# A change to a kernel

A Trainium2 kernel in Tile. Each change is traced through the code before it is run; then its result is given, and at the end why.

## The inputs

From the reference program:

~~~python
D_MODEL = 1024
BATCH = 1
SEQ = 256
DEPTH = 2
GRID_W = 64
N_GROUPS = 4
GROUP_W = D_MODEL // N_GROUPS
NA_HEADS = 4
NA_HEAD_DIM = GROUP_W // NA_HEADS
WIN_H = 8
WIN_W = 16
RWKV_HEADS = 4
RWKV_HEAD_DIM = GROUP_W // RWKV_HEADS
DECAY_LORA = 32
AAA_LORA = 32
GATE_LORA = 64
LN_X_EPS = 64e-5
POOL_GROUPS = 4
POOL_CH = GROUP_W // POOL_GROUPS
POOL_WINDOWS = (2, 4, 8, 16)
CONV_K = 3
FFN_DIM = 7 * D_MODEL // 2
N_EXPERTS = 8
TOP_K = 2
EXPERT_FFN = 7 * D_MODEL // 2
MOE_BLOCK = 256
N_DENSE = (DEPTH + 1) // 2
N_MOE = DEPTH // 2
RMS_EPS = 1e-6
RW_SHIFT_W = 3 * GROUP_W + DECAY_LORA + AAA_LORA
IN_W = 3 * GROUP_W + RW_SHIFT_W + GATE_LORA + GROUP_W + 3 * GROUP_W
kernel_name = 'hybrid_parallel_groups_encoder'
_drawn_inputs = setup_inputs
def setup_inputs(seed: int = 0) -> dict:
    key = jax.random.key(seed)
    keys = iter(jax.random.split(key, 32))
    def nrm(shape, std):
        return std * jax.random.normal(next(keys), shape, jnp.float32)
    def unif(shape, lo, hi):
        return jax.random.uniform(next(keys), shape, jnp.float32, lo, hi)
    G, L = GROUP_W, DEPTH
    return {
        'x': nrm((BATCH, SEQ, D_MODEL), 1.0),
        'c': nrm((BATCH, D_MODEL), 1.0),
        'ada_w': nrm((L, D_MODEL, 6 * D_MODEL), 0.5 * D_MODEL ** -0.5),
        'ada_b': nrm((L, 6 * D_MODEL), 0.02),
        'norm_g': 1.0 + nrm((L, 4, D_MODEL), 0.05),
        'w_in': nrm((L, D_MODEL, IN_W), D_MODEL ** -0.5),
        'w_out': nrm((L, N_GROUPS * G, D_MODEL), (N_GROUPS * G) ** -0.5),
        'na_rpb': nrm((L, NA_HEADS, 2 * WIN_H - 1, 2 * WIN_W - 1), 0.05),
        'rw_mu': unif((L, 2, RW_SHIFT_W), 0.0, 1.0),
        'rw_w0': unif((L, 2, G), -6.0, -1.0),
        'rw_w2': nrm((L, 2, DECAY_LORA, G), 0.5 * DECAY_LORA ** -0.5),
        'rw_a0': nrm((L, 2, G), 0.1),
        'rw_a2': nrm((L, 2, AAA_LORA, G), 0.5 * AAA_LORA ** -0.5),
        'rw_k_k': 0.85 + nrm((L, G), 0.05),
        'rw_k_a': 1.0 + nrm((L, G), 0.05),
        'rw_r_k': nrm((L, RWKV_HEADS, RWKV_HEAD_DIM), 0.1),
        'rw_lnx_w': 1.0 + nrm((L, G), 0.05),
        'rw_lnx_b': nrm((L, G), 0.02),
        'rw_g2': nrm((L, GATE_LORA, G), GATE_LORA ** -0.5),
        'pool_w': nrm((L, POOL_GROUPS, POOL_CH, POOL_CH), POOL_CH ** -0.5),
        'pool_scale': 1.0 + nrm((L, G), 0.1),
        'conv_w': nrm((L, CONV_K, G), CONV_K ** -0.5),
        'ffn_w1': nrm((N_DENSE, D_MODEL, FFN_DIM), D_MODEL ** -0.5),
        'ffn_w3': nrm((N_DENSE, D_MODEL, FFN_DIM), D_MODEL ** -0.5),
        'ffn_w2': nrm((N_DENSE, FFN_DIM, D_MODEL), FFN_DIM ** -0.5),
        'router_w': nrm((N_MOE, D_MODEL, N_EXPERTS), D_MODEL ** -0.5),
        'moe_w1': nrm((N_MOE, N_EXPERTS, D_MODEL, EXPERT_FFN), D_MODEL ** -0.5),
        'moe_w3': nrm((N_MOE, N_EXPERTS, D_MODEL, EXPERT_FFN), D_MODEL ** -0.5),
        'moe_w2': nrm((N_MOE, N_EXPERTS, EXPERT_FFN, D_MODEL), EXPERT_FFN ** -0.5),
    }
def setup_inputs(seed=0):
    import zlib
    import numpy as np
    out = dict(_drawn_inputs(seed))
    spreads = {}
    factors = {'na_rpb': 5.584, 'rw_w2': 4.566, 'rw_a0': 2.911, 'rw_lnx_w': 3.311, 'rw_lnx_b': 8.0}
    for name, (base, spread) in spreads.items():
        noise = np.random.default_rng([zlib.crc32(name.encode()), seed]).standard_normal(out[name].shape)
        drawn = base * np.exp(spread * noise) if base else spread * noise
        out[name] = __import__('jax').numpy.asarray(drawn.astype(out[name].dtype))
    for name, factor in factors.items():
        out[name] = (out[name] * factor).astype(out[name].dtype)
    return out
~~~

## The kernel

This version passes the check below. Parts that the changes do not touch are left out, as marked.

~~~python
from contextlib import ExitStack
import numpy as np
import concourse.bass as bass
import concourse.tile as tile
from concourse import mybir
from concourse._compat import with_exitstack
F32 = mybir.dt.float32
F32R = mybir.dt.float32r
U8 = mybir.dt.uint8
I32 = mybir.dt.int32
BF = mybir.dt.bfloat16
U32 = mybir.dt.uint32
AF = mybir.ActivationFunctionType
OP = mybir.AluOpType
AX = mybir.AxisListType
PSUM = bass.MemoryType.PSUM
T = 256
D = 1024
KB = D // 128
RMS_EPS = 1e-6
LN_X_EPS = 64e-5
DECAY = -0.6065306597126334
NE = 8
FFN_IT = 14
CAP = 96
NG = CAP // 32
SUP = (256, 256, 256, 128)
NCH = 42
NOV = 5
GB = 2
BATCH = 4
WINDOWS = (2, 4, 8, 16)
SH_M, SC_M, GT_M, SH_F, SC_F, GT_F = range(6)
_PC = [("mu", 14), ("w0", 4), ("a0", 4), ("kk", 2), ("ka", 2), ("rk", 2), ("lnw", 2), ("lnb", 2),
       ("ps", 2), ("cw", 6), ("ng", 32), ("ab", 48)]
PCO = {}
# ... lines 37 to 40 left out
NPC = _o
_CST = [("ident", 128), ("i2", 64), ("bones", 128), ("bones64", 128), ("m1s", 128), ("m1i", 128), ("m3", 128),
        ("iota", 128), ("it8", 8), ("tris", 128),
        ("slot", NG), ("ones", 128)]
CSO = {}
# ... lines 46 to 49 left out
NCST = _o
NLV = 5
NSLOT = 36
NHALF = 38
MRAW = 11
FV = (2, 4, 3)
ORDER = (('zzzzqaqaqaqrcrcrcrp00010a101a01f010f10p101a01a010f10c101a01f010f101a01p010a10f101f01a010a10f101a01fg'
# ... lines 57 to 59 left out
SWITCH = (99, 99)
FSTART = 1
HK = 3
HOLD = (1, 4)
HADA = 16
LATE = (3,)
XNA = (0,)
APARTS = (1, 1, 2, 2)
XPOS = 1
# ... lines 69 to 103 left out
        sb, tb = s[:, None] // b, t[None] // b
# ... lines 105 to 109 left out
def kernel_body(ctx, tc, x, cc, cst, cst2, msk, ada, pcol, lora, poolw, rpb, win, winl, wout,
# ... lines 111 to 113 left out
    per = ctx.enter_context(tc.tile_pool(name="per", bufs=1))
    wp = ctx.enter_context(tc.tile_pool(name="wp", bufs=2))
    psum = ctx.enter_context(tc.tile_pool(name="psum", bufs=4, space=PSUM))
    def pa(name="pa"):
        return psum.tile([128, 512], F32, name=name, tag="A", bufs=4)
    def pb(name="pb"):
        return psum.tile([128, 512], F32, name=name, tag="B", bufs=4)
    cs = per.tile([128, NCST], F32, name="cs")
    mk = per.tile([128, (NLV + 1) * 128], U8, name="mk")
    xr = per.tile([128, 2, D], F32, name="xr")
    row2 = per.tile([128, 2 * D], F32, name="row2")
    cB, gtB = row2[:, 0:D], row2[:, D:2 * D]
    pcs = [per.tile([128, NPC], F32, name=f"pcs{l}") for l in range(2)]
    mods = [per.tile([128, 6, KB], F32, name=f"mods{l}") for l in range(2)]
    gcol = [per.tile([128, 4, KB], F32, name=f"gcol{l}") for l in range(2)]
    epsc = per.tile([128, 3], F32, name="epsc")
    rt = per.tile([128, KB * NE + 128], F32, name="rt")
    identr = per.tile([128, 128], F32R, name="identr")
    trisb = per.tile([128, 128], BF, name="trisb")
    onesb = per.tile([128, 128], BF, name="onesb")
# ... lines 134 to 138 left out
    def C(n):
        o, w = CSO[n]
        return cs[:, o:o + w]
    ident = C("ident")
    def P(l, n, i=0, w=1):
        return pcs[l][:, PCO[n] + i:PCO[n] + i + w]
    def mm(o, a, b, start=True, stop=True):
        pe.matmul(o, a, b, start=start, stop=stop)
    def mm3(o, ah, al, bh, bl, start, stop):
        pe.matmul(o, ah, bh, start=start, stop=False)
        pe.matmul(o, ah, bl, start=False, stop=False)
        pe.matmul(o, al, bh, start=False, stop=stop)
    NOSYNC = mybir.DependencyInfo(mybir.DependencyClass.NoSync, mybir.DependencyReason.DATA)
    hold = {"free": 0, "n": 0, "ada": 0, "act": None, "dve": None}
    def hold_from(free, n, a, d):
        hold.update(free=free, n=n, ada=HADA, act=a, dve=d)
    def held(a_ops, d_ops):
        if hold["free"] > 0:
            hold["free"] -= 1
        elif hold["n"] > 0:
            hold["n"] -= 1
            for ops, by in ((a_ops, hold["act"]), (d_ops, hold["dve"])):
                for i in ops if by is not None else ():
                    tc.add_manual_dep(i.ins, by.ins.name, NOSYNC, reason="behind the nearer work")
    NR, NH = 3, 2
    xw = {"pool": None, "r": 0, "h": 0, "nr": 0, "nh": 0, "front": iter(())}
    def slot(kind, base, extra, tag, dt, name, width):
        if xw["pool"] is not None and xw[kind] % (base + extra) >= base:
            return xw["pool"].tile([128, width], dt, name=name, tag="x" + tag, bufs=extra)
        return wp.tile([128, width], dt, name=name, tag=tag, bufs=base)
    def raw_chunk(src, w=2048, parts=1):
        raw = next(xw["front"], None)
        if raw is None:
            xw["r"] += 1
            raw = slot("r", NR, xw["nr"], "raw", F32, "raw", 2048)
        for q in range(parts):
            c = slice(q * w // parts, (q + 1) * w // parts)
            nc.sync.dma_start(raw[:, c], src[:, c])
        return raw
# ... lines 178 to 190 left out
        def pieces(ts):
            def piece(j, n):
                h = j * 2 // n
                j -= h * n // 2
                return ts[h][:, j * 2048 // n:(j + 1) * 2048 // n]
            return piece
        return pieces(his), pieces(los)
    def extra(st, nr, nh):
        xw.update(pool=st.enter_context(tc.tile_pool(name="xw", bufs=1, reuse_waits="tile")), r=0, h=0, nr=nr, nh=nh)
        st.callback(lambda: xw.update(pool=None))
    def split(hi, lo, src):
        act.activation(hi, src, AF.Copy)
        dve.tensor_sub(lo, src, hi.bitcast(F32))
    def bcast_col(dst, col, mk_=None):
        for hf in range(2):
            p = (mk_ or pb)("bc")
            for j in range(4):
                mm(p[:, j * 128:(j + 1) * 128],
                   col[:, 4 * hf + j:4 * hf + j + 1].to_broadcast([128, 128]), ident)
            act.activation(dst[:, hf * 512:(hf + 1) * 512], p, AF.Copy)
    def ada_chunk(l, v, ch, parts=1):
        raw = raw_chunk(ada[l, v, ch], parts=parts)
        js = slice(2 * ch, 2 * ch + 2)
        for j in range(2):
            k = 2 * ch + j
            w = raw[:, j * D:(j + 1) * D]
            r = dve.tensor_tensor_reduce(w, w, cB, scale=1.0, scalar=P(l, "ab", v * KB + k), op0=OP.mult, op1=OP.add,
                                         accum_out=mods[l][:, v, k:k + 1])
            if hold["ada"] > 0:
                hold["ada"] -= 1
                tc.add_manual_dep(r.ins, hold["dve"].ins.name, NOSYNC, reason="behind the nearer work")
        if v in (SC_M, SC_F):
            w = 0 if v == SC_M else 2
            dve.scalar_tensor_tensor(gcol[l][:, w, js], mods[l][:, v, js], 1.0, P(l, "ng", w * KB + 2 * ch, 2),
                                     op0=OP.add, op1=OP.mult)
        if v in (GT_M, GT_F):
            w = 1 if v == GT_M else 3
            dve.tensor_mul(gcol[l][:, w, js], mods[l][:, v, js], P(l, "ng", w * KB + 2 * ch, 2))
    def ada_vec(l, v):
        for ch in range(4):
            ada_chunk(l, v, ch)
    pin = {"last": None, "pl": None}
    def use_lnexp():
        pl = act.preload_act_table_set("natural_log_exp_and_others")
        if pin["last"] is not None:
            tc.add_manual_dep(pl.ins, pin["last"].ins.name, NOSYNC, reason="table set after its last user")
        pin["pl"] = pl
    def after_pl(i):
        if pin["pl"] is not None:
            tc.add_manual_dep(i.ins, pin["pl"].ins.name, NOSYNC, reason="table set before its first user")
            pin["pl"] = None
        return i
    def other_set(i):
        pin["last"] = i
    def rsqrt_of(dst, src, scale, eps):
        after_pl(act.activation(dst, src, AF.Ln, scale=scale, bias=eps))
        act.activation(dst, dst, AF.Exp, scale=-0.5)
    def rstd_of(parts):
        rs = per.tile([128, 2], F32, name="rs", tag="rs", bufs=2)
        ss = per.tile([128, 2, 2], F32, name="ss", tag="ss", bufs=2)
        for tb in range(2):
            for i, ap in enumerate(parts[tb]):
                j = per.tile([128, 512], BF, name="junk", tag="junk", bufs=2)
                act.activation(j, ap, AF.Square, accum_out=ss[:, tb, i:i + 1])
            r = rs[:, tb:tb + 1]
            dve.tensor_add(r, ss[:, tb, 0:1], ss[:, tb, 1:2])
            rsqrt_of(r, r, 1.0 / D, epsc[:, 0:1])
        return rs
    HALF = [slice(0, 512), slice(512, 1024)]
    def x_halves():
        return [[xr[:, tb, h] for h in HALF] for tb in range(2)]
    def h_transposed(l, w, v_sh, al):
        HH, HL = [], []
        rs = rstd_of(x_halves())
        xn = [[None, None] for _ in range(2)]
        for tb in range(2):
            for i in range(2):
                xn[tb][i] = al("xn").rearrange("p a b -> p (a b)")
                if l + w in XNA:
                    act.activation(xn[tb][i], xr[:, tb, HALF[i]], AF.Copy, scale=rs[:, tb:tb + 1])
                else:
                    dve.tensor_scalar(xn[tb][i], xr[:, tb, HALF[i]], rs[:, tb:tb + 1], None, op0=OP.mult)
        for k2 in range(KB // 2):
            p = pb("ht").rearrange("p (j t) -> p j t", j=2)
            for j in range(2):
                k = 2 * k2 + j
                for tb in range(2):
                    pe.transpose(p[:, j, tb * 128:(tb + 1) * 128],
                                 xn[tb][k // 4][:, (k % 4) * 128:(k % 4 + 1) * 128], ident)
            hf = al("hf")
            for j in range(2):
                k = 2 * k2 + j
                a = act.activation(hf[:, j, :], p[:, j, :], AF.Identity, scale=gcol[l][:, w, k:k + 1],
                                   bias=mods[l][:, v_sh, k:k + 1])
            hh, hl = al("hhi", F32R), al("hlo", F32R)
            dve.tensor_copy(hh, hf)
            d = dve.tensor_sub(hl, hf, hh.bitcast(F32))
            if k2 == HK:
                hold_from(*HOLD, a, d)
            HH.append(hh)
            HL.append(hl)
        return HH, HL
    def v4(ap):
        return ap.rearrange("p (n f) -> p n f", n=4)
    def residual(ys, dst=None):
        rs = rstd_of(ys)
        for tb in range(2):
            for i, y in enumerate(ys[tb]):
                dve.tensor_mul(y, y, gtB[:, HALF[i]])
            for i, y in enumerate(ys[tb]):
                xh = xr[:, tb, HALF[i]]
                dve.scalar_tensor_tensor(xh, y, rs[:, tb:tb + 1], xh, op0=OP.mult, op1=OP.add)
                if dst is not None:
                    (nc.sync, act)[i].dma_start(dst[:, tb, HALF[i]], xh)
    def mixer(l, fillers):
        with ExitStack() as st:
            mp = st.enter_context(tc.tile_pool(name=f"mix{l}", bufs=1, reuse_waits="tile"))
            def slot_(name, dt=F32):
                return mp.tile([128, 512], dt, name=name, tag="s", bufs=NSLOT)
            def et(name, dt=F32):
                return slot_(name, dt).rearrange("p (e t) -> p e t", e=2)
            def n8(name):
                return slot_(name).rearrange("p (n f) -> p n f", n=8)
            def half(name):
                return mp.tile([128, 256], F32, name=name, tag="h", bufs=NHALF).rearrange("p (n f) -> p n f", n=4)
            HS = [slice(0, 64), slice(64, 128)]
            def mmh(o, a, b, start=True, stop=True):
                for h in HS:
                    mm(o[h], a[h], b[h], start, stop)
            lr = mp.tile([128, 5, T], F32, name="lr")
            pw = mp.tile([128, 2, 128], F32, name="pw")
            c2 = mp.tile([128, 2, 512], F32, name="c2")
            zr = mp.tile([128, 7, T + 2], F32, name="zr")
            omu = mp.tile([128, 14], F32, name="omu")
            hw0 = mp.tile([128, 4], F32, name="hw0")
            ha0 = mp.tile([128, 4], F32, name="ha0")
            oka = mp.tile([128, 2], F32, name="oka")
            pool.memset(zr[:, :, 0:1], 0.0)
            pool.memset(zr[:, :, T + 1:T + 2], 0.0)
            dve.tensor_scalar(omu, P(l, "mu", 0, 14), -1.0, 1.0, op0=OP.mult, op1=OP.add)
            dve.tensor_scalar(hw0, P(l, "w0", 0, 4), 0.5, None, op0=OP.mult)
            dve.tensor_scalar(ha0, P(l, "a0", 0, 4), 0.5, None, op0=OP.mult)
            dve.tensor_scalar(oka, P(l, "ka", 0, 2), -1.0, 1.0, op0=OP.mult, op1=OP.add)
            if l == 1:
                bcast_col(gtB, gcol[l][:, 1, :])
            hh, hl = h_transposed(l, 0, SH_M, et)
            def z_pair(ci, mk_, nb=2):
                if nb == 1:
                    hi, lo = chunk(winl[l], 1024)
                else:
                    hi, lo = chunk(win[l, ci])
                p = mk_("z").rearrange("p (b t) -> p b t", b=2)
                for b in range(nb):
                    for k in range(KB):
                        mm3(p[:, b, :], hi(b * KB + k, 16), lo(b * KB + k, 16), hh[k // 2][:, k % 2, :],
                            hl[k // 2][:, k % 2, :], k == 0, k == KB - 1)
                return p
            def shifted(b, e):
                return zr[:, b, 0:T] if e == 0 else zr[:, b, 2:T + 2]
            def cur(b):
                return zr[:, b, 1:T + 1]
            p = z_pair(0, pb, nb=1)
            act.activation(zr[:, 6, 1:T + 1], p[:, 0, :], AF.Copy)
            lin = mp.tile([128, 2, T], F32, name="lin")
            for e in range(2):
                act.activation(lin[:, e, :], cur(6), AF.Identity, scale=omu[:, e * 7 + 6:e * 7 + 7])
                dve.scalar_tensor_tensor(lin[:, e, :], shifted(6, e), P(l, "mu", e * 7 + 6), lin[:, e, :],
                                         op0=OP.mult, op1=OP.add)
                act.activation(lin[0:32, e, :], lin[0:32, e, :], AF.Tanh)
            act.activation(lin[64:128, 0, :], lin[64:128, 0, :], AF.Tanh, scale=0.5)
            dve.tensor_scalar(lin[64:128, 0, :], lin[64:128, 0, :], 0.5, 0.5, op0=OP.mult, op1=OP.add)
            def z_rwkv(i):
                p = z_pair(i, pb)
                act.activation(zr[:, 2 * i:2 * i + 2, 1:T + 1], p, AF.Copy)
            st_r = {}
            def zmix(b, name):
                z = et(name)
                for e in range(2):
                    act.activation(z[:, e, :], cur(b), AF.Identity, scale=omu[:, e * 7 + b:e * 7 + b + 1])
                    dve.scalar_tensor_tensor(z[:, e, :], shifted(b, e), P(l, "mu", e * 7 + b), z[:, e, :],
                                             op0=OP.mult, op1=OP.add)
                return z
            lora_ = {}
            def rw_lora(hp):
                ch = slice(hp * 128, (hp + 1) * 128)
                pw_ = pb("lw").rearrange("p (e t) -> p e t", e=2)
                pa_ = pb("la").rearrange("p (e t) -> p e t", e=2)
                ld = et("ld")
                av = et("av")
                for e in range(2):
                    mm(pw_[:, e, :], lr[:, e, ch], lin[:, e, :])
                    mm(pa_[:, e, :], lr[:, 2 + e, ch], lin[:, e, :])
                    i = 2 * e + hp
                    act.activation(ld[:, e, :], pw_[:, e, :], AF.Tanh, scale=0.5, bias=hw0[:, i:i + 1])
                    other_set(act.activation(av[:, e, :], pa_[:, e, :], AF.Tanh, scale=0.5, bias=ha0[:, i:i + 1]))
                dve.tensor_scalar(ld, ld, 0.5 * DECAY, 0.5 * DECAY, op0=OP.mult, op1=OP.add)
                dve.tensor_scalar(av, av, 0.5, 0.5, op0=OP.mult, op1=OP.add)
                lora_[hp] = (ld, av)
            def rw_prep(hp):
                ld, av = lora_[hp]
                zk = zmix(2 + hp, "zdk")
                sq = et("sq")
                act.activation(sq, zk, AF.Square, scale=P(l, "kk", hp))
                pss = pb("ss")
                mm(pss, C("bones"), sq.rearrange("p e t -> p (e t)"))
                iv = et("iv")
                dve.tensor_scalar(iv.rearrange("p e t -> p (e t)"), pss, 1e-12, None, op0=OP.max)
                after_pl(act.activation(iv, iv, AF.Ln))
                act.activation(iv, iv, AF.Exp, scale=-0.5)
                yield
                lc = et("lc")
                rst = c2[:, 0, :].rearrange("p (e t) -> p e t", e=2)
                dve.tensor_tensor_scan(lc[:, 0, :], rst[:, 0, :], ld[:, 0, :], 0.0, op0=OP.mult, op1=OP.add)
                dve.tensor_tensor_scan(lc[:, 1, ::-1], rst[:, 1, ::-1], ld[:, 1, ::-1], 0.0,
                                       op0=OP.mult, op1=OP.add)
                eX = et("eX")
                dve.tensor_sub(eX, lc, ld)
                act.activation(eX, eX, AF.Exp)
                eP = et("eP")
                act.activation(eP, lc, AF.Exp)
                eN = et("eN")
                act.activation(eN, lc, AF.Exp, scale=-1.0)
                yield
                kn = et("kn")
                dve.scalar_tensor_tensor(kn, zk, P(l, "kk", hp), iv, op0=OP.mult, op1=OP.mult)
                kf = et("kf")
                dve.tensor_scalar(kf, av, P(l, "ka", hp), oka[:, hp:hp + 1], op0=OP.mult, op1=OP.add)
                dve.tensor_mul(kf, kf, zk)
                zq = zmix(hp, "zdr")
                ar = [slot_("ar").rearrange("p (c m t) -> p c m t", c=4, m=2) for _ in range(2)]
                def c4(ap):
                    return ap.rearrange("p e (c t) -> p e c t", c=4)
                for e in range(2):
                    dve.scalar_tensor_tensor(ar[e][:, :, 0, :], c4(kn)[:, e], -1.0, c4(eX)[:, e],
                                             op0=OP.mult, op1=OP.mult)
                    dve.tensor_mul(ar[e][:, :, 1, :], c4(zq)[:, e], c4(eP)[:, e])
                dve.tensor_mul(kn, kn, av)
                bc = et("bc")
                dve.tensor_mul(bc, kn, eN)
                dve.tensor_mul(kf, kf, eN)
# ... lines 431 to 437 left out
            m3 = C("m3").rearrange("p (e t) -> p e t", e=2)
            def b4(ap):
                return ap.to_broadcast([128, 4] + list(ap.shape[2:]))
            bk = {}
            def rw_core(hp):
                R = st_r[hp]
# ... lines 444 to 447 left out
                def pq(name):
                    return bk[hp](name)[:, 0:256].rearrange("p (n f) -> p n f", n=4)
# ... lines 450 to 502 left out
                for i in range(4):
                    for e in range(2):
                        c = i if e == 0 else 3 - i
                        pu = pq("u")
                        mmh(pu[:, 0], ak[e][:, c], sV[e][:, c], True, i == 0)
                        if i:
                            mmh(pu[:, 0], ar[e][:, c, 0], Sb[e][:, c], False, True)
                        t_ = mp.tile([128, 64], F32, name="tU", tag="tU", bufs=4)
                        dve.tensor_copy(t_, pu[:, 0])
                        mmh(pu[:, 1], X[e][:, c], t_)
                        dve.tensor_copy(Ub[e][:, c], pu[:, 1])
                        if i < 3:
                            tc_ = c * 64 + (63 if e == 0 else 0)
                            dec = R["eP"][:, e, tc_:tc_ + 1]
                            if i:
                                sd = mp.tile([128, 64], F32, name="sd", tag="sd", bufs=4)
                                act.activation(sd, Sb[e][:, c], AF.Copy, scale=dec)
                            mmh(pu[:, 2], sK[e][:, c], sV[e][:, c], True, False)
                            mmh(pu[:, 2], sB[e][:, c], Ub[e][:, c], False, True)
                            cn = c + 1 if e == 0 else c - 1
                            if i:
                                dve.scalar_tensor_tensor(Sb[e][:, cn], pu[:, 2], dec, sd, op0=OP.mult, op1=OP.add)
                            else:
                                dve.tensor_scalar(Sb[e][:, cn], pu[:, 2], dec, None, op0=OP.mult)
                        yield
                yp = bk[hp]("y")
                for c in (1, 2, 0, 3):
                    seq = []
                    for e in range(2):
                        n = 4 * e + c
                        seq.append((sV[e][:, c], ark[:, n, :]))
                        seq.append((Ub[e][:, c], arb[:, n, :]))
                        if c != (0 if e == 0 else 3):
                            seq.append((Sb[e][:, c], ar[e][:, c, 1, :]))
                    for j, (a, b) in enumerate(seq):
                        mmh(yp[:, c * 64:(c + 1) * 64], a, b, j == 0, j == len(seq) - 1)
                yb = et("yb")
                act.activation(yb[:, 0, :], yp[:, 0:T], AF.Copy)
                yield
                y = yb[:, 0, :]
                p = bk[hp]("gm")
                mm(p[:, 0:T], C("bones64"), y)
                dve.tensor_sub(y, y, p[:, 0:T])
                sq = yb[:, 1, :]
                act.activation(sq, y, AF.Square)
                mm(p[:, T:2 * T], C("bones64"), sq)
                act.activation(sq, p[:, T:2 * T], AF.Ln, bias=epsc[:, 1:2])
                act.activation(sq, sq, AF.Exp, scale=-0.5)
                bn = et("bn")
                dve.scalar_tensor_tensor(bn[:, 0, :], cur(hp), P(l, "rk", hp), cur(2 + hp),
                                         op0=OP.mult, op1=OP.mult)
                p = bk[hp]("bo")
                mm(p[:, 0:T], C("bones"), bn[:, 0, :])
                mm(p[:, T:2 * T], lr[:, 4, hp * 128:(hp + 1) * 128], lin[:, 0, :])
                dve.tensor_mul(bn[:, 1, :], p[:, 0:T], cur(4 + hp))
                yield
                dve.tensor_mul(y, y, sq)
                dve.tensor_scalar(y, y, P(l, "lnw", hp), P(l, "lnb", hp), op0=OP.mult, op1=OP.add)
                dve.tensor_add(y, y, bn[:, 1, :])
                dve.tensor_mul(yrw[:, hp, :], y, p[:, T:2 * T])
                yield
            ya = {}
            late = []
            def out_proj(ci, y, first, last, half=None):
                bs = (0, 1) if half is None else (half,)
                yh, yl = et("yhi", F32R), et("ylo", F32R)
                for i in (bs if half is not None else (slice(0, 2),)):
                    split(yh[:, i], yl[:, i], y[:, i])
                if first:
                    for tb in range(2):
                        for hf in range(2):
                            ya[tb, hf] = pa(f"ya{tb}{hf}")
                if half is None:
                    hi, lo = chunk(wout[l, ci])
                else:
                    hi, lo = chunk(wout[l, ci][:, half * D:(half + 1) * D], D)
                def block(tb):
                    ts = slice(tb * 128, (tb + 1) * 128)
                    for hf in range(2):
                        for j, b in enumerate(bs):
                            i = 2 * j + hf
                            mm3(ya[tb, hf], yh[:, b, ts], yl[:, b, ts], hi(i, 4), lo(i, 4),
                                first and j == 0, last and b == 1)
                block(0)
                yield
                late.append(lambda: block(1))
                if ci not in LATE:
                    late.pop()()
                    yield
                if last:
                    for f in late:
                        f()
                    late.clear()
                    yield
            Y = {}
            def attention():
                p = z_pair(3, pa)
                qt = et("qt")
                act.activation(qt, p, AF.Copy, scale=0.125)
                yield
                kt = et("kt")
                p = z_pair(4, pa)
# ... lines 605 to 618 left out
                for qb in range(2):
                    qs = slice(qb * 128, (qb + 1) * 128)
                    sm = mp.tile([128, 2, 4], F32, name="sm", tag="sm", bufs=2)
                    yn = slot_("yn").rearrange("p (z t) -> p z t", z=2)[:, 0]
                    po = v4(pa("pv"))
                    for hp in range(2):
# ... lines 625 to 628 left out
                        for h in range(2):
                            mm(ps[h][:, 0:T], qt[HS[h], hp, qs], kt[HS[h], hp, :])
                        for h in range(2):
                            dve.tensor_add(s[:, h, :], ps[h][:, 0:T], bi[:, h, :])
                        dve.tensor_reduce(sm[:, 0, 2 * hp:2 * hp + 2], s, axis=AX.X, op=OP.max, negate=True)
                        for h in range(2):
                            i = 2 * hp + h
                            act.activation(s[:, h, :], s[:, h, :], AF.Exp, bias=sm[:, 0, i:i + 1],
                                           accum_out=sm[:, 1, i:i + 1])
                        yield
                        pT = pa("pT").rearrange("p (h k q) -> p h k q", h=2, k=2)
# ... lines 640 to 644 left out
                        for h in range(2):
                            i = 2 * hp + h
                            for k in range(2):
                                mm(po[:, i, HS[h]], pt[:, h, k, :], vn[:, k, hp * 128 + 64 * h:hp * 128 + 64 * h + 64],
                                   k == 0, k == 1)
                        yield
# ... lines 651 to 661 left out
            def wide(name):
                return mp.tile([128, 2, T + 32], F32, name=name, tag="wide", bufs=3)
            def pooling():
                PD = 16
# ... lines 666 to 676 left out
                for g, w in enumerate(WINDOWS):
                    dst = sa if g % 2 == 0 else sb
                    b0 = 0 if g < 2 else 1
                    n -= w // 2
                    dve.tensor_add(dst[:, b0:, 0:n], src[:, b0:, 0:n], src[:, b0:, w // 2:w // 2 + n])
# ... lines 682 to 690 left out
                for b in range(2):
                    mm(p[:, b, :], pw[:, b, :], d[:, b, :])
                    act.activation(y[:, b, :], p[:, b, :], AF.Identity, scale=P(l, "ps", b))
                yield
            def conv():
# ... lines 696 to 711 left out
                for b in range(2):
                    act.activation(y[:, b, :], pr[:, b, 0:T], AF.Identity, scale=P(l, "cw", b))
                    for k in (1, 2):
                        dve.scalar_tensor_tensor(y[:, b, :], pr[:, b, k:k + T], P(l, "cw", 2 * k + b), y[:, b, :],
                                                 op0=OP.mult, op1=OP.add)
                dve.tensor_mul(y, y, b_)
                yield
            yrw = et("yrw")
            def fill(n):
                for _ in range(n):
                    if fillers:
                        fillers.pop(0)()
                        yield
            def outs():
                yield from out_proj(0, Y["a"], True, False)
                yield from out_proj(1, Y["c"], False, False)
                yield from out_proj(2, Y["d"], False, False)
            def front():
                nc.sync.dma_start(lr, lora[l])
                z_rwkv(1)
                if l == 0:
# ... lines 733 to 753 left out
            def gate_row():
                if l == 0:
                    bcast_col(gtB, gcol[l][:, 1, :])
                yield
            parts = {"z": front(), "q": rw_prep(0), "0": rw_core(0), "a": attention(), "p": pooling(), "c": conv(),
                     "f": fill(99), "g": gate_row(), "r": rw_prep(1), "1": rw_core(1), "o": outs(),
                     "O": out_proj(3, yrw, False, False, 0)}
            needs = {"q": "z", "0": "q", "1": "r", "r": "z", "o": "apc", "O": "0", "g": "f" if l == 0 else ""}
            bk.update({0: pb, 1: pa})
            seen = {k: 0 for k in parts}
            def step(k):
# ... lines 765 to 767 left out
                if not seen[k]:
                    for j in needs.get(k, ""):
                        if j == "f":
                            while seen["f"] < 4:
                                step("f")
                        else:
                            while parts[j] is not None:
                                step(j)
# ... lines 776 to 788 left out
    def ffn_layer(l, fillers):
        with ExitStack() as st:
            extra(st, 4, 2)
            fp = st.enter_context(tc.tile_pool(name="ffn", bufs=2, reuse_waits="tile"))
            hal = lambda n, dt=F32: fp.tile([128, 2, T], dt, name=n, tag=n, bufs=2 if n == "hf" else 4)
# ... lines 794 to 796 left out
            def up(it):
# ... lines 798 to 806 left out
                sg = fp.tile([128, 2, T], F32, name="sg")
                other_set(act.activation(sg, g[0], AF.Silu))
                dve.tensor_mul(sg, sg, g[1])
                ah = fp.tile([128, 2, T], F32R, name="ah")
                al = fp.tile([128, 2, T], F32R, name="al")
                split(ah, al, sg)
                return ah, al
            def down(it, ah, al):
                hi, lo = chunk(ffn[it, 2])
                for tb in range(2):
                    ts = slice(tb * 128, (tb + 1) * 128)
                    for hf in range(2):
                        for b in range(2):
                            mm3(ya[tb][hf], ah[:, b, ts], al[:, b, ts], hi(2 * b + hf, 4), lo(2 * b + hf, 4),
                                it == 0 and b == 0, it == FFN_IT - 1 and b == 1)
# ... lines 822 to 836 left out
    def moe_router(l):
        rtg = per.tile([128, KB * NE + 128], F32, name="rtg")
        pool.memset(rtg[:, KB * NE:], 0.0)
        dve.tensor_mul(rtg[:, 0:KB * NE].rearrange("p (k e) -> p k e", e=NE),
                       rt[:, 0:KB * NE].rearrange("p (k e) -> p k e", e=NE),
                       gcol[l][:, 2, :, None].to_broadcast([128, KB, NE]))
        lb = per.tile([128, NE], F32, name="lb")
        rtr.append((rtg, lb))
    def moe_shift(l):
        lb = rtr[0][1]
        p = pb("lb")[:, 0:128]
        for k in range(KB):
            mm(p, mods[l][:, SH_F, k:k + 1].to_broadcast([128, 128]), rt[:, k * NE:k * NE + 128],
               k == 0, k == KB - 1)
        act.activation(lb, p[:, 0:NE], AF.Copy)
    def moe_layer(l):
        with ExitStack() as st:
            ep = st.enter_context(tc.tile_pool(name="moe", bufs=2, reuse_waits="tile"))
            one = st.enter_context(tc.tile_pool(name="moe1", bufs=1, reuse_waits="tile"))
            ring = ["raw"] * NR + ["hl"] * (2 * NH) + ["mw"] * MRAW
            mw = {"n": 0}
            def weights(src):
                kind = ring[mw["n"] % len(ring)]
                mw["n"] += 1
                pool_, bufs = {"raw": (wp, NR), "hl": (wp, 2 * NH), "mw": (ep, MRAW)}[kind]
                t = pool_.tile([128, 2048], F32, name="mw", tag=kind, bufs=bufs)
                nc.sync.dma_start(t, src)
                return lambda c, n: t[:, c:c + n]
            rtg, lb = rtr[0]
            moe_shift(l)
            m8 = one.tile([128, 2, 8], F32, name="m8")
            i8 = one.tile([128, 2, 8], U32, name="i8")
            lg = one.tile([128, 2, NE], F32, name="lg")
            pls = []
            hTs = one.tile([128, 2, 2, 4, 128], F32, name="hT", tag="yhl")
            for tb in range(2):
                pl = pa("pl")[:, 0:128]
                hT = [hTs[:, tb, 0], hTs[:, tb, 1]]
                for k4 in range(2):
# ... lines 876 to 879 left out
                    if k4:
                        act.activation(hT[k4], p, AF.Copy)
                    else:
                        dve.tensor_copy(hT[k4], p)
                for k in range(KB):
                    mm(pl, hT[k // 4][:, k % 4, :], rtg[:, k * NE:k * NE + 128], k == 0, k == KB - 1)
                pls.append(pl)
            rs = rstd_of(x_halves())
            for tb in range(2):
                dve.scalar_tensor_tensor(lg[:, tb, :], pls[tb][:, 0:NE], rs[:, tb:tb + 1], lb,
                                         op0=OP.mult, op1=OP.add)
                dve.max(m8[:, tb, :], lg[:, tb, :])
                dve.max_index(i8[:, tb, :], m8[:, tb, :], lg[:, tb, :])
            sel1 = one.tile([128, 2, NE], F32, name="sel1")
            sel2 = one.tile([128, 2, NE], F32, name="sel2")
            selb = one.tile([128, 2, NE], BF, name="selb")
            gate = one.tile([128, 2, NE], F32, name="gate")
            gw = one.tile([128, 2, 4], F32, name="gw")
            posm = one.tile([128, 2, NE], F32, name="posm")
# ... lines 899 to 903 left out
            pp = pa("pos")
            mm(pp[:, 0:8], trisb, selb[:, 0, :])
            mm(pp[:, 8:16], trisb, selb[:, 1, :], True, False)
            mm(pp[:, 8:16], onesb, selb[:, 0, :], False, True)
            dve.scalar_tensor_tensor(posm, pp[:, 0:16].rearrange("p (b e) -> p b e", b=2), 1.0, selb,
                                     op0=OP.add, op1=OP.mult)
            yac = one.tile([128, 2, D], F32, name="yac")
            def gates():
                dve.tensor_sub(gw[:, :, 0], m8[:, :, 1], m8[:, :, 0])
                act.activation(gw[:, :, 1], gw[:, :, 0], AF.Exp)
                dve.tensor_scalar(gw[:, :, 2], gw[:, :, 1], 1.0, None, op0=OP.add)
                dve.reciprocal(gw[:, :, 2], gw[:, :, 2])
                dve.tensor_mul(gw[:, :, 3], gw[:, :, 1], gw[:, :, 2])
                for tb in range(2):
                    dve.tensor_scalar(gate[:, tb, :], sel1[:, tb, :], gw[:, tb, 2:3], None, op0=OP.mult)
                    dve.scalar_tensor_tensor(gate[:, tb, :], sel2[:, tb, :], gw[:, tb, 3:4], gate[:, tb, :],
                                             op0=OP.mult, op1=OP.add)
            def gather(pos):
                oh = ep.tile([128, 2, CAP], F32, name="oh", tag="oh", bufs=2)
# ... lines 923 to 925 left out
                xe = ep.tile([128, KB, CAP], F32, name="xe", tag="xe", bufs=2)
                def step(k2):
                    p = pa("gx").rearrange("p (j t) -> p j t", j=2)[:, :, 0:CAP]
                    for j in range(2):
                        ks = slice((2 * k2 + j) * 128, (2 * k2 + j + 1) * 128)
                        for tb in range(2):
                            mm(p[:, j, :], xr[:, tb, ks], oh[:, tb, :], tb == 0, tb == 1)
                    for j in range(2):
                        k = 2 * k2 + j
                        act.activation(xe[:, k, :], p[:, j, :], AF.Identity,
                                       scale=gcol[l][:, 2, k:k + 1], bias=mods[l][:, SH_F, k:k + 1])
                return xe, [lambda k2=k2: step(k2) for k2 in range(KB // 2)]
            def rows_of(dst, pos, n):
                for tb in range(2):
                    for e0 in range(0, n, 4):
                        es = slice(e0, min(e0 + 4, n))
                        ne = es.stop - e0
                        dg = one.tile([128, 4, 128], BF, name="dg", tag="dg", bufs=2)[:, 0:ne]
                        dve.tensor_tensor(dg, ident[:, None, :].to_broadcast([128, ne, 128]),
                                          pos[:, tb, es, None].to_broadcast([128, ne, 128]), op=OP.mult)
                        p = pa("pr").rearrange("p (e t) -> p e t", t=128)[:, 0:ne]
                        mm(p, onesb, dg)
                        act.activation(dst[:, es, tb * 128:(tb + 1) * 128], p, AF.Copy)
            def slot_map(x):
                x.oT = one.tile([128, NG, T], F32R, name="oT", tag="oT")
                dve.tensor_tensor(x.oT, x.row[:, None, :].to_broadcast([128, NG, T]),
                                  C("slot")[:, :, None].to_broadcast([128, NG, T]), op=OP.is_equal)
            class Expert:
                def __init__(self, src, row, gate, gi, xe, n=None):
                    self.src, self.row, self.gate, self.gi, self.xe = src, row, gate, gi, xe
                    self.y, self.n, self.reg = None, n, None
                def rest(self, f, otherwise=None):
                    if self.n is None:
                        f()
                        return
                    if self.reg is None:
                        self.reg = nc.values_load(self.n, engines=(mybir.EngineType.PE,), min_val=0, max_val=2 * T)
                    with tc.If(self.reg > 32 * GB) as more:
                        f()
                    if otherwise is not None:
                        with more.Else():
                            otherwise()
            zb = one.tile([128, 512], BF, name="zb")
            pool.memset(zb, 0.0)
            def clear(p):
                mm(p, onesb, zb, True, True)
            def up(x, s, tasks):
                w = SUP[s]
# ... lines 974 to 976 left out
                def part(n, pc, gs):
                    for i in range(kk):
                        k = n * kk + i
                        for g in gs:
                            for j in range(4):
                                mm(us[g][32 * j:32 * j + 32, 0:2 * w],
                                   x.xe[:, k, 32 * g:32 * g + 32],
                                   pc((i * 4 + j) * 2 * w, 2 * w), k == 0, k == KB - 1)
                for m in range(0, KB // kk, BATCH):
# ... lines 986 to 991 left out
                    x.rest(lambda: [part(n, pc, range(GB, NG)) for n, pc in pcs_],
                           (lambda: [clear(us[g]) for g in range(GB, NG)]) if m == 0 else None)
                while tasks:
                    tasks.pop(0)()
                return us
            def gated(s, us):
                w = SUP[s]
                sgs = []
                for u in us:
                    sg = ep.tile([128, 256], F32, name="sg", tag="sg", bufs=NG)[:, 0:w]
                    other_set(act.activation(sg, u[:, 0:w], AF.Silu))
                    dve.tensor_mul(sg, sg, u[:, w:2 * w])
                    sT = ep.tile([128, 256], F32, name="sT", tag="sT", bufs=2 * NG)[:, 0:w]
                    dve.transpose(sT, sg)
                    sgs.append(sT)
                return sgs
            def down(x, s, aT):
# ... lines 1009 to 1013 left out
                def part(b, pc, gs):
                    for g in gs:
                        for q in range(4):
                            h, pr = q // 2, q % 2
                            m = 2 * b + pr
                            mm(x.y[g][32 * q:32 * q + 32, :], aT[g][:, 32 * m:32 * m + 32],
                               pc(pr * D + h * 512, 512), s == 0 and b == 0, last and b == nb - 1)
                pcs_ = []
# ... lines 1022 to 1024 left out
                x.rest(lambda: [part(*a, range(GB, NG)) for a in pcs_],
                       (lambda: [clear(x.y[g]) for g in range(GB, NG)]) if s == 0 else None)
            def outputs(x):
                x.yhl = one.tile([128, 2, NG, 512], F32R, name="yhl", tag="yhl")
                for g in range(NG):
                    act.activation(x.yhl[:, 0, g, :], x.y[g], AF.Copy)
                    dve.tensor_sub(x.yhl[:, 1, g, :], x.y[g], x.yhl[:, 0, g, :].bitcast(F32))
            def back(x, tb, first):
                ps = [pa("cb0"), pa("cb1")]
                for m in range(2):
                    for g in range(NG):
                        for h in range(2):
                            hs = slice(64 * h, 64 * h + 64)
                            mm(ps[h], x.oT[hs, g, tb * 128:(tb + 1) * 128], x.yhl[hs, m, g, :],
                               m == 0 and g == 0, m == 1 and g == NG - 1)
                for h in range(2):
                    y = yac[:, tb, HALF[h]]
                    gt = x.gate[:, tb:tb + 1]
                    if first:
                        act.activation(y, ps[h], AF.Copy, scale=gt)
                    else:
                        dve.scalar_tensor_tensor(y, ps[h], gt, y, op0=OP.mult, op1=OP.add)
            def finish_tasks(x, first):
                outputs(x)
                return [lambda tb=tb: back(x, tb, first) for tb in range(2)]
            cand = one.tile([128, 16], F32, name="cand")
            oc = one.tile([128, 8], F32, name="oc")
            oi = one.tile([128, 8], U32, name="oi")
            of = one.tile([128, 8], I32, name="of")
            nt = one.tile([128, NE], I32, name="nt")
            ox = one.tile([128, 8], I32, name="ox")
            oif = one.tile([128, 8], F32, name="oif")
            osec = one.tile([128, 8], F32, name="osec")
            def count():
                p = pa("cnt")
                mm(p[:, 0:8], onesb, selb[:, 0, :], True, False)
                mm(p[:, 0:8], onesb, selb[:, 1, :], False, True)
                dve.tensor_copy(nt, p[:, 0:8])
                dve.tensor_scalar(cand[:, 0:8], p[:, 0:8], float(-CAP), None, op0=OP.add)
                dve.tensor_scalar(cand[:, 8:16], p[:, 0:8], float(-2 * CAP), None, op0=OP.add)
                dve.max(oc, cand)
                dve.max_index(oi, oc, cand)
                dve.tensor_scalar(of, oc, 0.0, None, op0=OP.is_gt)
                dve.tensor_copy(oif, oi)
                dve.tensor_scalar(osec, oif, 7.5, None, op0=OP.is_gt)
                dve.scalar_tensor_tensor(oif, osec, -8.0, oif, op0=OP.mult, op1=OP.add)
                dve.tensor_scalar(ox, oif, float(NCH), None, op0=OP.mult)
                dve.tensor_scalar(osec, osec, float(CAP), float(CAP), op0=OP.mult, op1=OP.add)
            def fixed(e):
                return lambda n: moe[e * NCH + n]
            xes = {}
            prow = cB.bitcast(BF).rearrange("p (e t) -> p e t", e=NE)
            def prepare(e):
                xes[e], steps = gather(posm[:, :, e])
                return steps
# ... lines 1080 to 1104 left out
            def more(x, s):
                e = x.gi
                if s == 1 and e + 1 < NE:
                    return prepare(e + 1)
                if e == 0 and s == 0:
                    return [lambda: rows_of(prow, posm, NE)]
                if e == NE - 1 and s == 0:
                    return [lambda: bcast_col(gtB, gcol[l][:, 3, :], pa)]
                return []
            def units():
                for e in range(NE):
                    x = Expert(fixed(e), prow[:, e, :], gate[:, :, e], e, xes[e], nt[0:1, e:e + 1])
                    for s in range(len(SUP)):
                        yield x, s, e == 0
            run(units(), more)
            def over(i):
                ov = nc.values_load(of[0:1, i:i + 1], min_val=0, max_val=1)
                with tc.If(ov > 0):
                    base = nc.sync.value_load(ox[0:1, i:i + 1], min_val=0, max_val=(NE - 1) * NCH)
                    def src(n):
                        return moe[bass.ds(base + n, 1)].rearrange("o p f -> p (o f)")
                    es = one.tile([128, NE], F32, name="es", tag="es")
                    dve.tensor_scalar(es, it8, oif[:, i:i + 1], None, op0=OP.is_equal)
                    pe2 = one.tile([128, 2, 2], F32, name="pe2", tag="pe2")
                    tmp = one.tile([128, NE], F32, name="etmp", tag="etmp")
                    for tb in range(2):
                        for q, a in ((0, posm), (1, gate)):
                            dve.scalar_tensor_tensor(tmp, a[:, tb, :], 1.0, es, op0=OP.mult, op1=OP.mult,
                                                     accum_out=pe2[:, q, tb:tb + 1])
                    dve.tensor_scalar(pe2[:, 0, :], pe2[:, 0, :], osec[:, i:i + 1], None, op0=OP.subtract)
                    xe, steps = gather(pe2[:, 0, :])
                    for f in steps:
                        f()
                    orow = one.tile([128, 1, T], BF, name="orow", tag="orow")
# ... lines 1139 to 1146 left out
    for hf in range(2):
        p = pb("cB")
        mm(p, rt[0:1, 0:128], gtB[0:1, HALF[hf]])
        other_set(act.activation(cB[:, HALF[hf]], p, AF.Silu))
    use_lnexp()
    for ch in range(4):
        ada_chunk(0, SC_M, ch, APARTS[ch])
        ada_chunk(0, SH_M, ch, APARTS[ch])
        if ch == XPOS:
            nc.sync.dma_start(xr, x)
        if ch == 2:
            nc.sync.dma_start(cs[:, 0:128], cst[:, 0:128])
    mixer(0, [lambda v=v, ch=ch: ada_chunk(0, v, ch) for v in FV for ch in range(4)])
    if stop == 1:
        nc.sync.dma_start(out, xr)
# ... lines 1162 to 1173 left out
def _pack(inp):
    g = {k: np.asarray(v) for k, v in inp.items()}
    L = 2
# ... lines 1177 to 1182 left out
    def colw(a, n):
        return a.reshape(a.shape[:-1] + (n, 128))
    pc = np.zeros((L, 128, NPC), f)
    def put(l, n, a):
        a = np.moveaxis(a, -1, 0).reshape(128, -1)
        pc[l, :, PCO[n]:PCO[n] + a.shape[1]] = a
# ... lines 1189 to 1231 left out
    for i, pr in enumerate(pairs):
        if pr is None:
            wi[:, i] = w[:, :, 512:768].reshape(L, KB, 128, 256).transpose(0, 2, 1, 3).reshape(L, 128, 2048)
        else:
            wi[:, i] = np.stack([blk(pr[0]), blk(pr[1])], axis=2).reshape(L, 128, 2048)
    o["win"] = wi
# ... lines 1238 to 1262 left out
_INS = ["x", "cc", "cst", "cst2", "msk", "ada", "pcol", "lora", "poolw", "rpb", "win", "winl", "wout", "ffn",
        "router", "moe"]
def kernel(**inputs):
# ... lines 1266 to 1271 left out
    for name in _INS:
        a = packed[name]
        arrays[f"in_{name}_dram"] = a
        args.append(nc.dram_tensor(f"in_{name}_dram", a.shape, mybir.dt.from_np(a.dtype),
                                   kind="ExternalInput").ap())
    args.append(nc.dram_tensor("out_0_dram", (128, 2, D), F32, kind="ExternalOutput").ap())
    with _tile.TileContext(nc) as tc:
# ... lines 1279 to 1283 left out
~~~

## The check

Each version is built for the chip and then run in the instruction-level simulator with its race detector on. The run must end, and the outputs must be finite and agree with the reference within bounds. A version can fail by a data race, a semaphore race, a deadlock, NaN or inf, wrong values, a read of memory that it has not written, or a refusal by the build. The simulator fills memory that was never written with NaN and refuses most reads of bytes that still belong to an earlier tile. Tile gives a tile its slot at its first write; tiles of one tag take their slots in the order in which the code first writes them, while other ready work may be reordered; a deadlock over slots is found when the kernel is built.

## Change 1, to the kernel above

~~~diff
--- before.py
+++ after.py
@@ -251,7 +251,11 @@
         for tb in range(2):
             for i, ap in enumerate(parts[tb]):
                 j = per.tile([128, 512], BF, name="junk", tag="junk", bufs=2)
-                act.activation(j, ap, AF.Square, accum_out=ss[:, tb, i:i + 1])
+                if i:
+                    dve.tensor_tensor_reduce(j, ap, ap, scale=1.0, scalar=0.0, op0=OP.mult, op1=OP.add,
+                                             accum_out=ss[:, tb, i:i + 1])
+                else:
+                    act.activation(j, ap, AF.Square, accum_out=ss[:, tb, i:i + 1])
             r = rs[:, tb:tb + 1]
             dve.tensor_add(r, ss[:, tb, 0:1], ss[:, tb, 1:2])
             rsqrt_of(r, r, 1.0 / D, epsc[:, 0:1])
~~~

### Trace

1. Hunk one, the only one, is in `rstd_of`. For `i == 1` the ScalarE `act.activation(j, ap, AF.Square, accum_out=...)` becomes a VectorE `dve.tensor_tensor_reduce(j, ap, ap, ...)`. For `i == 0` the activation stays. It touches the `junk` tag (2 slots of [128, 512] BF), column `ss[:, tb, 1:2]`, and `ap`. No new tile, tag, bank request or explicit semaphore appears.

2. Loop by hand. tb=0, i=0: ScalarE writes a junk tile and `ss[:,0,0:1]`. tb=0, i=1: VectorE writes the next junk tile and `ss[:,0,1:2]`. tb=1 repeats with two more junk tiles and `ss[:,1,0:1]`, `ss[:,1,1:2]`. Four writes fill all four F32 columns, each before its `dve.tensor_add(r, ss[:, tb, 0:1], ss[:, tb, 1:2])`. No column is read unwritten.

3. Could the add read a stale accumulator? The Trainium skill's VectorE page warns that a same-engine read after write through a [P,1] value can be stale without a semaphore. Here the tile `ss` is tracked and Tile generates the semaphores for read-after-write on it, so the add waits for both the ScalarE and the VectorE writer.

4. Is the arithmetic the same? `ada_chunk` uses the same call with `op0=OP.mult, op1=OP.add`, `scalar` being the bias that starts the sum. With `scalar=0.0` the sum is 0 + Σ ap·ap, the sum of squares that `AF.Square` with `accum_out` gave. The bf16 `j` is a discarded product. `accum_out` is a slice of `ss`, F32, so the kept sum is not low precision. The shapes [128,512], [128,512], [128,512] agree.

5. Junk reuse: each slot gets one writer and no reader, so successive tiles need only a write-after-write order, and the pool's releases provide it. No wait cycle follows, because neither writer depends on a later junk tile.

6. Which memory is `ap`? First caller: `h_transposed` passes `x_halves()`, slices of `xr`, a `per` tile in SBUF. Both inputs are SBUF with the same start partition 0, so the quadrant hazard does not arise. `moe_layer` also passes `x_halves()`. These calls are legal.

7. Second caller: `residual(ys)` does `rs = rstd_of(ys)`. What is `ys`? In the mixer, `out_proj` makes `ya[tb, hf] = pa(f"ya{tb}{hf}")`, and `pa` is `psum.tile([128, 512], F32, ..., tag="A")`. The `mm3(ya[tb, hf], ...)` calls accumulate there. The call of `residual` in the mixer falls in the unprinted tail, and the one in `ffn_layer` is left out too. No SBUF copy of `ya` is printed, however; `residual` multiplies `y` by `gtB` in place and its [tb][half] list has exactly `ya`'s shape. In `ffn_layer`, `down` likewise accumulates by `mm3(ya[tb][hf], ...)`, so that target must be PSUM, TensorE having no other output.

8. Is a VectorE instruction with both inputs in PSUM legal? Before the change, ScalarE took one PSUM input, which is allowed. Now `tensor_reduce`'s two tensor inputs are `ap, ap`. Correcting the name: the instruction is `tensor_tensor_reduce`, with `in0 = in1 = ap`. The PSUM page of the Trainium skill says a VectorE instruction may take at most one tensor input from PSUM, and that with two the second reads as zeros without an error on the chip. Both operands being the same tile gives no exemption there.

9. How do the printed neighbours treat this? `dve.tensor_mul(y, y, gtB[:, HALF[i]])` has one PSUM input; `dve.tensor_mul(sg, sg, g[1])` copies through `Silu` into SBUF first; `dve.tensor_mul(sg, sg, u[:, w:2 * w])` does too. The changed line is the only printed one with two.

10. What shows if the operand is let through? For i=1 the products are ap·0, so `ss[:, tb, 1:2]` is 0, and `rs` comes from half of the row: about √2 too large. That would enter `xr` in each residual add of the `ya` tiles, finite but wrong.

11. Other places: the ScalarE and VectorE reads of different `ya` halves hit different banks, since each tile is one bank. Nothing grows in space.

12. Weighing: semaphores, slots and arithmetic close. The fault is the two PSUM inputs of the `residual` call, independent of schedule. The operand rule is broken as the instruction is built, so refusal by the build is forecast first; wrong values by the zeroed operand are the second reading.

Verdict before the run: the build refuses it (chance of passing: 14 in 100).

### Result

The version was refused by the build.

~~~text
AssertionError: custom_op TENSOR_TENSOR_REDUCE: in0 and in1 are both PSUM; copy one to SBUF first
  line 1163, in kernel_body: mixer(0, [lambda v=v, ch=ch: ada_chunk(0, v, ch) for v in FV for ch in range(4)])
  line 792, in mixer: residual([[ya[tb, 0], ya[tb, 1]] for tb in range(2)])
  line 300, in residual: rs = rstd_of(ys)
  line 255, in rstd_of: dve.tensor_tensor_reduce(j, ap, ap, scale=1.0, scalar=0.0, op0=OP.mult, op1=OP.add,
~~~

## Trying a fix

Step 8 found it: `TENSOR_TENSOR_REDUCE` with `in0` and `in1` both `ap`, reached from `residual` at line 300 with the `ya` banks. A repair must copy one operand into SBUF without bf16 rounding; a single F32 `junk` slot costs the same 2 KiB.

~~~diff
--- before.py
+++ after.py
@@ -251,7 +251,8 @@
         for tb in range(2):
             for i, ap in enumerate(parts[tb]):
-                j = per.tile([128, 512], BF, name="junk", tag="junk", bufs=2)
+                j = per.tile([128, 512], F32, name="junk", tag="junk", bufs=1)
                 if i:
-                    dve.tensor_tensor_reduce(j, ap, ap, scale=1.0, scalar=0.0, op0=OP.mult, op1=OP.add,
+                    dve.tensor_copy(j, ap)
+                    dve.tensor_tensor_reduce(j, j, ap, scale=1.0, scalar=0.0, op0=OP.mult, op1=OP.add,
                                              accum_out=ss[:, tb, i:i + 1])
                 else:
~~~

Only `ap` remains in PSUM, and the copy is exact F32. Writing over the first input follows `ada_chunk`. Space stays at 2 KiB per partition. One slot makes ScalarE and VectorE alternate, but neither writer needs a later junk tile, so no cycle arises. The remaining risks are another `junk` user in left-out lines with a different count, and scheduling changes around the held work. Both look small beside the direct cure. Chance of passing: 86 in 100.

The patched version passed the check.

The run confirms that the build and the simulator accept the F32 copy and the single `junk` slot together; neither was tested alone, and the patched version was not run on a chip. The forecast's "must" is too strong: leaving PSUM operands to the activation would also remove the second PSUM input, and a bf16 copy was not tried. The patch cures the fault for the check and keeps the `i == 1` sum on VectorE. It gives up the overlap of two `junk` writers and adds a copy. The forecast's other `junk` user was a guess at left-out lines.

## Why change 1 failed

The Trainium skill's PSUM page gives the rule: a VectorE instruction takes at most one tensor input from PSUM. The message shows that the same tile given as `in0` and `in1` counts as two. It reaches the new line from `residual`, to which `mixer` passes the `ya` tiles that `pa` makes in PSUM. Before the change both halves went through ScalarE's `act.activation(j, ap, AF.Square, ...)`, which reads a single tensor, so the helper could take either memory. The calls with `x_halves()` stay in SBUF and do not meet the rule.

On a chip. The build refuses this version, so no program exists and nothing reaches a chip.

On a chip. The build refuses this version, so no program exists and nothing reaches a chip.

The trace in hindsight. The forecast was right: refusal by the build was ranked before wrong values. Steps 7 and 8 decided it and hold. Step 7 left the mixer's call of `residual` to unprinted lines; the message prints it and settles that doubt. Step 8 corrects its own `tensor_reduce` to `tensor_tensor_reduce`. The zeroed input of step 10, with `rs` about √2 too large, was not run, since the build refused first. The patched version passed with one input of the reduction copied to SBUF.

To carry over. When work moves from ScalarE to a two-input VectorE instruction inside a shared helper, check the memory of the operand for every caller: at most one tensor input may be in PSUM, and a PSUM tile given twice counts as two.
